# A change to a kernel

A Trainium2 kernel in raw Bass. Each change is traced through the code before it is run; then its result is given, and at the end why.

## The inputs

From the reference program:

~~~python
D_MODEL = 1024
BATCH = 1
SEQ = 1024
DEPTH = 1
N_META = 16
BLOCK = 128
SB_HEADS = 8
SB_HEAD_DIM = 64
SB_WIDTH = SB_HEADS * SB_HEAD_DIM
HG_HEADS = 4
HG_EXPAND = 128
HG_HEAD_DIM = 128
HG_F_WIDTH = HG_HEADS * HG_EXPAND
HG_WIDTH = HG_HEADS * HG_HEAD_DIM
MIX_WIDTH = SB_WIDTH + HG_WIDTH
IN_WIDTH = 3 * SB_WIDTH + 2 * HG_F_WIDTH + 2 * HG_WIDTH
D_FF = -(-8 * D_MODEL // (3 * 256)) * 256
RMS_EPS = 1e-6
kernel_name = "hymba_stickbreak_hgrn2_hybrid"
_drawn_inputs = setup_inputs
def setup_inputs(seed: int = 0) -> dict:
    key = jax.random.key(seed)
    ks = jax.random.split(key, 16)
    f32 = jnp.float32
    nrm = lambda k, shape, s: jax.random.normal(k, shape, f32) * s
    return {
        "x": nrm(ks[0], (BATCH, SEQ, D_MODEL), 1.0),
        "meta_tokens": nrm(ks[1], (N_META, D_MODEL), 1.0),
        "norm1_g": 1.0 + nrm(ks[2], (DEPTH, D_MODEL), 0.02),
        "w_in": nrm(ks[3], (DEPTH, D_MODEL, IN_WIDTH), D_MODEL ** -0.5),
        "sb_norm_g": 1.0 + nrm(ks[4], (DEPTH, SB_WIDTH), 0.02),
        "hg_norm_g": 1.0 + nrm(ks[5], (DEPTH, HG_WIDTH), 0.02),
        "hg_lb_logits": nrm(ks[6], (DEPTH + 1, HG_F_WIDTH), 0.5),
        "w_out": nrm(ks[7], (DEPTH, MIX_WIDTH, D_MODEL), MIX_WIDTH ** -0.5),
        "norm2_g": 1.0 + nrm(ks[8], (DEPTH, D_MODEL), 0.02),
        "w_gate": nrm(ks[9], (DEPTH, D_MODEL, D_FF), D_MODEL ** -0.5),
        "w_up": nrm(ks[10], (DEPTH, D_MODEL, D_FF), D_MODEL ** -0.5),
        "w_down": nrm(ks[11], (DEPTH, D_FF, D_MODEL), D_FF ** -0.5),
        "final_norm_g": 1.0 + nrm(ks[12], (D_MODEL,), 0.02),
    }
def setup_inputs(seed=0):
    import zlib
    import numpy as np
    out = dict(_drawn_inputs(seed))
    spreads = {}
    factors = {'sb_norm_g': 4.888, 'hg_norm_g': 7.726, 'norm2_g': 4.975, 'final_norm_g': 2.889}
    for name, (base, spread) in spreads.items():
        noise = np.random.default_rng([zlib.crc32(name.encode()), seed]).standard_normal(out[name].shape)
        drawn = base * np.exp(spread * noise) if base else spread * noise
        out[name] = __import__('jax').numpy.asarray(drawn.astype(out[name].dtype))
    for name, factor in factors.items():
        out[name] = (out[name] * factor).astype(out[name].dtype)
    return out
~~~

## The kernel

This version passes the check below. Parts that the changes do not touch are left out, as marked.

~~~python
import concourse.bass as bass
from concourse import mybir
from contextlib import ExitStack
F32 = mybir.dt.float32
F32R = mybir.dt.float32r
BF16 = mybir.dt.bfloat16
I32 = mybir.dt.int32
ALU = mybir.AluOpType
ACT = mybir.ActivationFunctionType
P = 128
D = 1024
SEQ = 1024
META = 16
L = SEQ + META
KT = D // P
TT = SEQ // P
SB_HEADS, SB_DIM = 8, 64
HG_HEADS, HG_DIM = 4, 128
SB_WIDTH = SB_HEADS * SB_DIM
HG_WIDTH = HG_HEADS * HG_DIM
SBQ, SBK, SBV, HGQ, HGF, HGI, HGG = (512 * n for n in range(7))
# ... lines 22 to 24 left out
SB_SCALE = SB_DIM ** -0.5
MASKED = -1e30
CW = 256
CHUNK = KT * CW
HALF = 512
UNIT = 4
LEVELS = [1, 2, 4, 8, 16, 32, 64]
class Signal:
    def __init__(self, sem, credit=0):
        self.sem, self.credit = sem, credit
    def done(self, n):
# ... lines 36 to 63 stand in the diff
    CHUNKS.append((("A", _j), 0, USE[_j - 1, "b2"] if _j else None))
    if _j < 5:
        CHUNKS.append((("B", _j), 1, USE[_j - 1, "g1"] if _j else None))
    elif _j == 6:
        CHUNKS.append((("B", _j), 1, USE[5, "q1"]))
# ... lines 69 to 79 stand in the diff
    w_in_v = w_in[0].rearrange("(k p) n -> p k n", p=P)
    w_out_v = w_out[0].rearrange("(k p) n -> p k n", p=P)
# ... lines 82 to 85 left out
    with ctx:
        def sb(name, shape, dt=F32, stack=ctx):
            return stack.enter_context(nc.sbuf_tensor(name, shape, dt))
        def signal(name, credit=0):
            return Signal(ctx.enter_context(nc.semaphore(name)), credit)
        ident = sb("ident", [P, P])
        ident_bf = sb("ident_bf", [P, P], BF16)
        hidden_bf = sb("hidden_bf", [P, P], BF16)
        ones = sb("ones", [P, P])
        ones_pair = sb("ones_pair", [P, 2])
        level_mask = sb("level_mask", [P, len(LEVELS), P // 2])
        gain = sb("gain", [P, D])
        small = sb("small", [P, 96])
        sbg, hgg = small[:, 0:4], small[:, 4:8]
# ... lines 100 to 103 left out
        eps = small[:, 38:39]
        root, inv = small[:, 40:56], small[:, 56:72]
        table_load = small[:, 72:73]
        meta_decay = sb("meta_decay", [P, 2 * META])
        meta_rows = sb("meta_rows", [META, P])
        act_hi = sb("a_hi", [P, KT, L], F32R)
        act_lo = sb("a_lo", [P, KT, L], F32R)
# ... lines 111 to 115 left out
        U = UNIT * P
        with ExitStack() as heads:
# ... lines 118 to 124 stand in the diff
                    x_in = mixed
                    x_meta = sb("x_meta", [META, D], stack=first)
                    x_norm = sb("x_norm", [P, 2, D], stack=first)
# ... lines 128 to 137 left out
                fac = {h: sb(f"fac{h}", [P, U // (2 * h), 4], stack=hg) for h in LEVELS[1:]}
                total = sb("total", [P, UNIT], stack=hg)
                scores = sb("scores", [P, U], stack=hg)
# ... lines 141 to 152 stand in the diff
                h_norm = sb("h_norm", [P, 2, D], stack=n2s)
                h_sq = sb("h_sq", [P, 2, D], stack=n2s)
            f_hi = sb("f_hi", [P, 2, 2, SEQ], F32R, stack=ff)
# ... lines 156 to 160 left out
        ps = ctx.enter_context(nc.psum_tensor("ps", [P, 8 * HALF], F32))
        def bank(n, w=HALF, rows=P):
            return ps[0:rows, n * HALF:n * HALF + w]
        X_PARTS = [slice(0, HALF), slice(HALF, SEQ)]
# ... lines 165 to 167 left out
        UNITS = [(h, half) for h in range(HG_HEADS) for half in range(2)]
        slots = [(w_hi[:, 0], w_lo[:, 0]), (w_hi[:, 1], w_lo[:, 1]), (d_hi[:], d_lo[:])]
        def out_bank(c, t):
            return 4 + t % (2 if c == 3 else 4)
        def ffn_tile(n, first=False):
            if first:
                return (n % 2, n // 2) + ((6, 4), (7, 5), (0, 1), (2, 3))[n]
# ... lines 175 to 182 stand in the diff
                nc.tensor.matmul(psum, wh, al, start=False, stop=False)
                last = nc.tensor.matmul(psum, wl, ah, start=False, stop=k == KT - 1)
            return last
        def natural_group(slot, cols, psum, order=range(KT), before_last=None):
# ... lines 187 to 196 left out
        eps_set, bounds, fills = signal("eps_set"), signal("bounds"), signal("fills")
        x_came = [signal(f"x_came{t}") for t in range(TT + 1)]
        w_came, w_high, w_low = signal("w_came"), signal("w_high"), signal("w_low")
        p_done, p_evac = signal("p_done"), signal("p_evac")
        g_silu = signal("g_silu")
# ... lines 202 to 214 left out
        h_scaled, h_mixed = signal("h_scaled"), signal("h_mixed")
        z_done = signal("z_done")
# ... lines 217 to 223 stand in the diff
        s_mixed = signal("s_mixed")
        m_hi, m_lo = signal("m_hi"), signal("m_lo")
# ... lines 226 to 239 left out
        class Norm:
# ... lines 241 to 247 left out
            def cols(self, t, rows):
                return META_COLS if rows == META else bass.ts(t, P)
            def stats(self, act, t, s, rows=P):
                act.wait_ge(self.normed.sem, self.normed.free(t + 1))
                nc.scalar.activation(self.square[0:rows, s], self.src(t, s, rows), ACT.Square,
                                     accum_out=ssq[0:rows, s:s + 1]).then_inc(self.summed.sem, 1)
# ... lines 254 to 288 left out
        def load_chunk(sp, name):
# ... lines 290 to 294 left out
            if kind == "O":
                parts = [(dst, w_out_v[:, :, j * CW:(j + 1) * CW])]
            elif kind == "B" and j >= 4:
                parts = [(dst, w_in_v[:, :, SBQ + (j - 4) * P:SBQ + (j - 2) * P])]
            else:
                two = {"A": (HGF, HGI), "B": (HGQ, HGG)}[kind] if j < 4 else (SBK, SBV)
                parts = [(dst[:, :, b * P:(b + 1) * P], w_in_v[:, :, c + j % 4 * P:c + (j % 4 + 1) * P])
                         for b, c in enumerate(two)]
            for d, src in parts:
                sp.dma_start(d, src).then_inc(w_came.sem, 16 if len(parts) == 2 else 32)
# ... lines 305 to 317 left out
        def low_chunk(dve, name, part=None):
# ... lines 319 to 322 left out
            if part != 0:
                last.then_inc(w_low.sem, 1)
        def slot_of(name):
# ... lines 326 to 356 stand in the diff
                    a = part * HALF + c * P
# ... lines 358 to 364 stand in the diff
            part = 0 if kind == "bm" else int(u[-1])
            cols = THIRDS[part] if kind in "ab" else X_PARTS[part]
            w = cols.stop - cols.start
            act.wait_ge(p_done.sem, p_done.done(n + 1))
            if kind == "a" and j < 4:
                nc.scalar.activation(bf[:, par, cols], bank(b, w), ACT.Sigmoid)
                last = nc.scalar.activation(bk[:, par, cols], bank(b, w), ACT.Sigmoid, scale=-1.0)
            elif kind == "a":
                own = min(cols.stop, SEQ) - cols.start
                last = nc.scalar.activation(bf[:, par, META + cols.start:META + cols.start + own],
                                            bank(b, own), ACT.Copy)
                if own < w:
                    last = nc.scalar.activation(bf[:, par, 0:META], bank(b, w)[:, own:], ACT.Copy)
# ... lines 378 to 384 stand in the diff
                if j >= 2 and not part:
                    act.wait_ge(h_mixed.sem, h_mixed.done(2 * (j - 1)))
                if j == 1 and not part:
                    act.wait_ge(n1.normed.sem, n1.normed.done(TT + 1))
                last = nc.scalar.activation(gate_buf[par][:, cols], bank(b), ACT.Sigmoid)
            last.then_inc(p_evac.sem, 1)
        def right(ap, h):
            return ap.rearrange("p (b two j) -> p b two j", two=2, j=h)[:, :, 1, :]
        def unit_scores(pe, n):
            head, half = UNITS[n]
            par = head % 2
            pe.wait_ge(tree.sem, tree.done(8 * n + 8))
            pe.wait_ge(started.sem, started.done(n + 1 if half == 0 else n))
# ... lines 398 to 401 left out
            if half == 0 and head:
                pe.wait_ge(h_scaled.sem, h_scaled.done(2 * head))
# ... lines 404 to 426 left out
        def unit_outputs(pe, n):
            head, half = UNITS[n]
# ... lines 429 to 449 left out
        def meta_transpose(pe, head):
            pe.wait_ge(meta_k.sem, meta_k.done(2 * head + 2))
            if head:
                pe.wait_ge(advanced.sem, advanced.done(8 * head))
# ... lines 454 to 460 stand in the diff
                j = h + 1
                if h >= 0:
# ... lines 463 to 592 left out
        def recurrence_vector(dve):
# ... lines 594 to 651 left out
            def prepare(j):
                par = j % 2
                dve.wait_ge(p_evac.sem, p_evac.done(USE[j, "a2"] + 1))
# ... lines 655 to 665 left out
                nc.vector.tensor_tensor(meta_decay[:, META:], bk[:, par, SEQ:L], meta_decay[:, 0:META],
                                        ALU.mult).then_inc(meta_k.sem, 1)
                dve.wait_ge(p_evac.sem, p_evac.done(USE[j, "q1"] + 1))
                tree_steps(dve, 2 * j)
            dve.wait_ge(fills.sem, 1)
            for h in range(-1, HG_HEADS):
# ... lines 672 to 691 left out
                for half in range(2):
                    if j < HG_HEADS:
                        n = USE[j, f"g{half}"]
                        g = gate_buf[j % 2][:, X_PARTS[half]]
                        dve.wait_ge(p_evac.sem, p_evac.done(n + 1))
                        nc.vector.tensor_tensor(g, g, bank(bank_of(n)), ALU.mult).then_inc(g_silu.sem, 1)
                if h >= 0:
# ... lines 699 to 824 stand in the diff
            act.wait_ge(p_done.sem, p_done.done(len(USES)))
            nc.scalar.activation(tok_hi[:, t, X_PARTS[half]], mixed[:, t, X_PARTS[half]], ACT.Copy)\
                .then_inc(m_hi.sem, 1)
        def split_vector(dve, t, half):
# ... lines 829 to 925 stand in the diff
                for t in range(TT):
# ... lines 927 to 934 left out
                def load(c, j, before):
# ... lines 936 to 939 left out
                    else:
                        src = w_gate_v if c == "g" else w_up_v
                        sp.dma_start(w_raw[:].rearrange("p (k n) -> p k n", k=KT),
                                     src[:, :, bass.ts(j, CW)]).then_inc(came[c].sem, 16)
# ... lines 944 to 963 left out
            def _(pool):
                pool.dma_start(gain[:], norm1_g[0:1, :].to_broadcast([P, D])).then_inc(gain1.sem, 16)
                nc.gpsimd.memset(ident[:], 0.0).then_inc(filled.sem, 1)
# ... lines 967 to 969 left out
                with nc.allow_non_contiguous_dma(reason="a gain for each partition"):
                    for dst, src in ((sbg, sb_g[0]), (hgg, hg_g[0]), (logit0, lb_logits[0]), (logit1, lb_logits[1])):
                        pool.dma_start(dst, src.rearrange("(t p) -> p t", p=P)).then_inc(consts.sem, 16)
# ... lines 973 to 975 left out
                nc.gpsimd.memset(hidden_bf[:], 0.0).then_inc(filled.sem, 1)
# ... lines 977 to 993 left out
                pool.wait_ge(n1.turned.sem, n1.turned.done(TT + 1))
# ... lines 995 to 1001 stand in the diff
                    pool.dma_start(h_res[:, t, :], x2[t * P:(t + 1) * P, :]).then_inc(x_back.sem, 16)
                pool.wait_ge(n2.normed.sem, n2.normed.done(TT))
                pool.dma_start(gain[:], final_g.rearrange("(a n) -> a n", a=1).to_broadcast([P, D]))\
# ... lines 1005 to 1011 stand in the diff
                    n1.stats(act, t, t % 2, rows_of(t))
# ... lines 1013 to 1028 left out
                nc.scalar.activation(one_minus, one_x, ACT.Sigmoid).then_inc(bounds.sem, 1)
                evacuate(act, 0, "b1")
                high_chunk(act, ("B", 0))
                evacuate(act, 0, "a2")
# ... lines 1033 to 1039 stand in the diff
                high_chunk(act, ("O", 2), (o_proj, TT))
                high_chunk(act, ("O", 3), (o_proj, 2 * TT))
# ... lines 1042 to 1058 left out
                def groups(j, par, first=False):
                    for n in range(4):
                        ft, th, g_bank, _ = ffn_tile(n, first)
                        act.wait_ge(gu_done.sem, gu_done.done(4 * j + (n + 1)))
                        nc.scalar.activation(silu[:, n % 2], bank(g_bank), ACT.Sigmoid).then_inc(gate_sig.sem, 1)
# ... lines 1064 to 1085 left out
                for t in range(TT):
# ... lines 1087 to 1092 left out
                    nc.scalar.activation(std[:, t % 2:t % 2 + 1], ssq[:, t % 2:t % 2 + 1], ACT.Sqrt,
                                         scale=1.0 / D, bias=eps).then_inc(e_root.sem, 1)
# ... lines 1095 to 1100 stand in the diff
                dve.sem_inc(n2.lo.sem, 4)
                dve.wait_ge(gain1.sem, 16)
                def scale(t):
# ... lines 1104 to 1119 left out
                low_part(TT)
                dve.wait_ge(bounds.sem, 3)
# ... lines 1122 to 1129 stand in the diff
                    dve.wait_ge(o_proj.sem, o_proj.done(TT * c + t + 1))
                    h = h_res[:, t, c * CW:(c + 1) * CW]
# ... lines 1132 to 1216 left out
            def _(pe):
# ... lines 1218 to 1220 left out
                for step in (0, 1, 2, 3, "a0", 4, 5, "b0", 6, 7, "a1", 8, "b1", "a2", "b2"):
                    if isinstance(step, int):
                        n1.transposes(pe, step, step % 2, rows_of(step))
                    else:
                        tiles = min(TT + 1, -(-THIRDS[int(step[1])].stop // P))
                        pe.wait_ge(n1.lo.sem, n1.lo.done(2 * tiles))
# ... lines 1227 to 1238 left out
                def out_group(c, t):
# ... lines 1240 to 1242 left out
                    if t == 0:
                        pe.wait_ge(w_low.sem, w_low.done(CHUNK_NO["O", c] + 1))
# ... lines 1245 to 1262 stand in the diff
                            pe.wait_ge(low["g"].sem, 1)
                            pe.wait_ge(n2.lo.sem, n2.lo.done(8))
# ... lines 1265 to 1273 left out
                pe.wait_ge(n2.lo.sem, n2.lo.done(2 * TT))
# ... lines 1275 to 1316 left out
def kernel(**inputs):
# ... lines 1318 to 1323 left out
    for name in _INS:
        a = _np.ascontiguousarray(inputs[name])
        arrays[f"in_{name}_dram"] = a
        args.append(nc.dram_tensor(f"in_{name}_dram", a.shape, _mybir.dt.from_np(a.dtype), kind="ExternalInput").ap())
    for i, (shape, dtype) in enumerate(_OUTS):
        dt = _mybir.dt.from_np(_np.dtype(dtype))
        args.append(nc.dram_tensor(f"out_{i}_dram", shape, dt, kind="ExternalOutput").ap())
# ... lines 1331 to 1333 left out
~~~

## The check

Each version is built for the chip and then run in the instruction-level simulator with its race detector on. The run must end, and the outputs must be finite and agree with the reference within bounds. A version can fail by a data race, a semaphore race, a deadlock, NaN or inf, wrong values, a read of memory that it has not written, or a refusal by the build. The simulator fills memory that was never written with NaN and refuses most reads of bytes that still belong to an earlier tile.

## Change 1, to the kernel above

~~~diff
--- before.py
+++ after.py
@@ -36,28 +36,27 @@
         return n + self.credit
     def free(self, n):
         return n
+CUTS = {0: [0, 144], 1: [0, 272], 2: [0, 400], 3: [0, 272, 528], 4: [0, 272, 656], 5: [0, 400, 784],
+        6: [0, 400, 912], 7: [0, 272, 656, 1040]}
+PIECES = []
+for _row in range(4 * TT):
+    _cuts = CUTS[_row % TT]
+    for _lo, _hi in reversed(list(zip(_cuts, _cuts[1:]))):
+        PIECES.append((_row // TT, _row % TT, _lo, _hi, _cuts[-1], _row % 2))
+PER_PAIR = len(PIECES) // 4
 def key_tiles(lo, hi):
-    tiles = [(META + P * j, P, j) for j in range(TT) if lo <= META + P * j < hi]
-    return tiles + ([(0, META, TT)] if lo == 0 else [])
-PIECES = []
-for _unit in range(4 * TT * 2):
-    _pair, _blk, _par = _unit // 16, _unit // 2 % 8, _unit % 2
-    _w = META + P * (_blk + 1)
-    for _lo, _hi in ([(0, _w)] if _w <= 2 * HALF else [(META + HALF, _w), (0, META + HALF)]):
-        PIECES.append((_pair, _blk, _par, _lo, _hi, _w, _unit % 2))
-PER_PAIR = len(PIECES) // 4
-GROUPS = []
-for _n, (_pair, _blk, _par, _lo, _hi, _w, _u) in enumerate(PIECES):
-    _t = key_tiles(_lo, _hi)
-    for _a in range(0, len(_t), 4):
-        GROUPS.append((_n, _t[_a:_a + 4], _hi == _w and _a == 0, _lo == 0 and _a + 4 >= len(_t)))
-GROUPS_OF = [[g for g, x in enumerate(GROUPS) if x[0] == n] for n in range(len(PIECES))]
-HALF_ENDS = [max(n for n, pc in enumerate(PIECES) if pc[0] == e // 2 and pc[1] == 4 * (e % 2) + 3) for e in range(8)]
+    tiles = [(META + P * j, j) for j in range(TT) if lo <= META + P * j < hi]
+    return tiles + ([(0, TT)] if lo == 0 else [])
+def last_piece(row):
+    return max(n for n, pc in enumerate(PIECES) if pc[0] * TT + pc[1] == row)
+HALF_ENDS = [last_piece(TT * (e // 2) + 4 * (e % 2) + 3) for e in range(8)]
 HEAD_USES = ["a0", "a1", "a2", "b0", "b1", "b2", "bt0", "bt1", "bm", "q0", "q1", "g0", "g1"]
 PAIR_USES = HEAD_USES[:11]
+LATE_USES = ["a0", "a1", "a2", "q0", "b0", "b1", "b2", "bt0", "bt1", "bm", "q1"]
 THIRDS = [slice(0, 352), slice(352, 704), slice(704, L)]
 FIRST_USES = ["a0", "b0", "a1", "b1", "a2", "b2"] + HEAD_USES[6:]
-USES = [(j, u) for j in range(8) for u in (FIRST_USES if j == 0 else HEAD_USES if j < 4 else PAIR_USES)]
+USES = [(j, u) for j in range(8) for u in (FIRST_USES if j == 0 else HEAD_USES if j < 4 else
+                                 PAIR_USES if j == 4 else LATE_USES)]
 USE = {ju: n for n, ju in enumerate(USES)}
 CHUNKS = []
 for _j in range(8):
@@ -69,11 +68,17 @@
 CHUNKS += [(("O", 0), 0, USE[7, "b2"]), (("O", 1), 1, USE[7, "q1"])]
 CHUNK_NO = {c[0]: n for n, c in enumerate(CHUNKS)}
 CHUNK_NO["O", 2], CHUNK_NO["O", 3] = len(CHUNKS), len(CHUNKS) + 1
-FILL = {0: "a0", 1: "a1", 3: "a2", 5: "b0", 6: "b1", 7: "b2", 8: "bt0", 9: "bt1", 10: "bm", 12: "q0", 14: "q1"}
-NORM_AT = {}
-for _e, _n in enumerate(HALF_ENDS[:7]):
-    NORM_AT[_n + (4 if _e % 2 == 0 else 3)] = (_e, "sums")
-    NORM_AT[_n + (6 if _e % 2 == 0 else 5)] = (_e, "spread")
+FIRST_FILL = {2: ["b0.0"], 3: ["b0.1"], 4: ["b1.0"], 5: ["b1.1"], 6: ["b2.0"], 7: ["b2.1"], 8: ["bt0"],
+              9: ["bt1", "bm"], 10: ["q1.0"], 11: ["q1.1"]}
+LATER_FILL = {2: ["a0.0"], 3: ["a0.1"], 4: ["a1.0"], 5: ["a1.1"], 6: ["a2.0"], 7: ["a2.1", "q0.0"], 8: ["q0.1"],
+              9: ["b0.0", "b0.1"], 10: ["b1.0", "b1.1"], 11: ["b2.0", "b2.1"], 12: ["bt0", "bt1"],
+              13: ["bm", "q1.0"], 14: ["q1.1"]}
+FILL = {}
+for _pair, _fill in enumerate((FIRST_FILL, LATER_FILL, LATER_FILL)):
+    for _m, _parts in _fill.items():
+        FILL[_pair * PER_PAIR + _m] = [(5 + _pair, _part) for _part in _parts]
+SUMS_AT = {n + 2: e for e, n in enumerate(HALF_ENDS[:7])}
+SPREAD_AT = {n + 4: e for e, n in enumerate(HALF_ENDS[:7])}
 def hybrid_layer(nc, x, meta, norm1_g, w_in, sb_g, hg_g, lb_logits, w_out, norm2_g,
                  w_gate, w_up, w_down, final_g, out):
     x2, out2 = x[0], out[0]
@@ -118,7 +123,8 @@
             mixed = sb("mixed", [P, KT, SEQ], stack=heads)
             bq = sb("bq", [P, 2, SEQ], stack=heads)
             bf = sb("bf", [P, 2, L], stack=heads)
-            bv = sb("bv", [P, 2, (TT + 1) * P], stack=heads)
+            bv = sb("bv", [P, 2, L], stack=heads)
+            bv_meta = sb("bv_meta", [P, 2, P], stack=heads)
             with ExitStack() as hg:
                 bk = sb("bk", [P, 2, L], stack=hg)
                 with ExitStack() as first:
@@ -141,12 +147,10 @@
                 kd_nat = sb("kd_nat", [P, U], stack=hg)
                 state = sb("state", [P, UNIT + 1, P], stack=hg)
             with ExitStack() as at:
-                beta = sb("beta", [P, 2, L], stack=at)
-                later = sb("later", [P, 2, L], stack=at)
-                probs = sb("probs", [P, 2, L], stack=at)
-                probs_t = sb("probs_t", [P, 3, HALF], stack=at)
-                squares = sb("squares", [P, HALF], stack=at)
-                spread = sb("spread", [P, HALF], stack=at)
+                beta = sb("beta", [P, 2, 2, L], stack=at)
+                probs = sb("probs", [P, 2, 2, L], stack=at)
+                probs_t = sb("probs_t", [P, 2, HALF], stack=at)
+        squares, spread = gain[:, 0:HALF], gain[:, HALF:2 * HALF]
         gate_buf = (g_even[:], gain[:])
         with ExitStack() as ff:
             with ExitStack() as n2s:
@@ -175,8 +179,8 @@
             return n // 2, n % 2, 2 * (n % 2), 2 * (n % 2) + 1
         def ffn_slot(c, first=False):
             return slots[{"g": 2, "u": 0, "d": 1}[c] if not first else {"g": 0, "u": 1}[c]]
-        def turned_group(weights, tile, cols, psum, a_hi=act_hi, a_lo=act_lo):
-            for k in range(KT):
+        def turned_group(weights, tile, cols, psum, a_hi=act_hi, a_lo=act_lo, steps=range(KT)):
+            for k in steps:
                 c = slice(k * CW + tile * P, k * CW + tile * P + P)
                 wh, wl, ah, al = weights[0][:, c], weights[1][:, c], a_hi[:, k, cols], a_lo[:, k, cols]
                 nc.tensor.matmul(psum, wh, ah, start=k == 0, stop=False)
@@ -217,7 +221,7 @@
         beta_done, sig_done = signal("beta_done"), signal("sig_done")
         scanned, w_done = signal("scanned"), signal("w_done")
         t_done = signal("t_done")
-        pt_even, pt_odd = signal("pt_even"), signal("pt_odd")
+        pt_first, pt_second = signal("pt_first"), signal("pt_second")
         av_done, av_evac = signal("av_done"), signal("av_evac")
         s_square, s_sum, s_root = signal("s_square"), signal("s_sum"), signal("s_root")
         s_inv, s_wide, s_spread = signal("s_inv"), signal("s_wide"), signal("s_spread")
@@ -326,31 +330,33 @@
             return name[1] % 2 if name[0] == "O" else "AB".index(name[0])
         def bank_of(n):
             return (5, 7)[n % 2] if USES[n][0] < 5 else 7
-        def project(pe, j, u):
+        def project(pe, j, u, piece=None):
             n = USE[j, u]
             b, par, kind = bank_of(n), j % 2, u.rstrip("012")
             part = 0 if kind == "bm" else int(u[-1])
             cols = THIRDS[part] if kind in "ab" else X_PARTS[part]
             w = cols.stop - cols.start
-            back = 2 if USES[n][0] < 5 else 1
-            if n >= back:
-                pe.wait_ge(p_evac.sem, p_evac.done(n - back + 1))
-                if j == 5 and u == "a0":
-                    pe.wait_ge(p_evac.sem, p_evac.done(n))
-            if u in ("a0", "a1") and 0 < j < 5:
-                pe.wait_ge(g_silu.sem, g_silu.done(2 * j - 1 + part))
-            if kind in "ab":
-                pe.wait_ge(w_low.sem, w_low.done(CHUNK_NO["A", j] + 1))
-            if kind in "qg":
-                pe.wait_ge(w_low.sem, w_low.done(CHUNK_NO["B", j if j < 4 else j - j % 2] + 1))
+            steps = range(KT) if piece is None else range(KT // 2 * piece, KT // 2 * (piece + 1))
+            if not piece:
+                back = 2 if USES[n][0] < 5 else 1
+                if n >= back:
+                    pe.wait_ge(p_evac.sem, p_evac.done(n - back + 1))
+                    if j == 5 and u == "a0":
+                        pe.wait_ge(p_evac.sem, p_evac.done(n))
+                if u in ("a0", "a1") and 0 < j < 5:
+                    pe.wait_ge(g_silu.sem, g_silu.done(2 * j - 1 + part))
+                if kind in "ab":
+                    pe.wait_ge(w_low.sem, w_low.done(CHUNK_NO["A", j] + 1))
+                if kind in "qg":
+                    pe.wait_ge(w_low.sem, w_low.done(CHUNK_NO["B", j if j < 4 else j - j % 2] + 1))
             if kind == "a":
-                last = turned_group(slots[0], 0, cols, bank(b, w))
+                last = turned_group(slots[0], 0, cols, bank(b, w), steps=steps)
             elif kind == "b":
-                last = turned_group(slots[0], 1, cols, bank(b, w))
+                last = turned_group(slots[0], 1, cols, bank(b, w), steps=steps)
             elif kind == "q":
-                last = turned_group(slots[1], 0 if j < 4 else j % 2, cols, bank(b))
+                last = turned_group(slots[1], 0 if j < 4 else j % 2, cols, bank(b), steps=steps)
             elif kind == "g":
-                last = turned_group(slots[1], 1, cols, bank(b))
+                last = turned_group(slots[1], 1, cols, bank(b), steps=steps)
             elif kind == "bt":
                 pe.wait_ge(p_evac.sem, p_evac.done(USE[j, "b2"] + 1))
                 for c in range(UNIT):
@@ -358,7 +364,8 @@
                     last = nc.tensor.transpose(bank(b)[:, c * P:(c + 1) * P], bv[:, par, a:a + P], ident[:])
             else:
                 last = nc.tensor.transpose(bank(b, P, META), bv[:, par, META_COLS], ident[:])
-            last.then_inc(p_done.sem, 1)
+            if piece != 0:
+                last.then_inc(p_done.sem, 1)
         def evacuate(act, j, u):
             n = USE[j, u]
             b, par, kind = bank_of(n), j % 2, u.rstrip("012")
@@ -378,7 +385,7 @@
             elif kind in ("b", "bt"):
                 last = nc.scalar.activation(bv[:, par, cols], bank(b, w), ACT.Copy)
             elif kind == "bm":
-                last = nc.scalar.activation(bv[0:META, par, SEQ:], bank(b, P, META), ACT.Copy)
+                last = nc.scalar.activation(bv_meta[0:META, par], bank(b, P, META), ACT.Copy)
             elif kind == "q":
                 last = nc.scalar.activation(bq[:, par, cols], bank(b), ACT.Copy)
             else:
@@ -454,7 +461,7 @@
             nc.tensor.transpose(bank(6, P, META), meta_decay[:, META:], ident[:]).then_inc(meta_turned.sem, 1)
         def meta_growth(pe, head):
             pe.wait_ge(meta_nat.sem, meta_nat.done(head + 1))
-            nc.tensor.matmul(bank(6, P), meta_rows[:], bv[0:META, head % 2, SEQ:],
+            nc.tensor.matmul(bank(6, P), meta_rows[:], bv_meta[0:META, head % 2],
                              start=True, stop=True).then_inc(meta_grown.sem, 1)
         def recurrence_tensor(pe):
             for h in range(-1, HG_HEADS):
@@ -699,126 +706,122 @@
                     if h == HG_HEADS - 1:
                         dve.wait_ge(g_silu.sem, g_silu.done(2 * HG_HEADS))
                     finish(2 * h + 1)
-        NP, NG = len(PIECES), len(GROUPS)
-        def fill_of(n):
-            pair, m = n // PER_PAIR, n % PER_PAIR
-            if pair == 3 or m not in FILL or (pair == 0 and FILL[m] in ("a0", "a1", "a2", "b0")):
-                return None
-            return 5 + pair, FILL[m]
-        NORM_ORDER = [NORM_AT[n] for n in sorted(NORM_AT)]
+        NP = len(PIECES)
+        def filling(n, place):
+            parts = FILL.get(n, [])
+            for j, part in parts[place:place + 1]:
+                u, _, piece = part.partition(".")
+                yield j, u, int(piece) if piece else None
+        def tiles_of(n):
+            return key_tiles(PIECES[n][2], PIECES[n][3])
         def attention_tensor(pe):
             def score(n):
-                pair, b, par, lo, hi, width, buf = PIECES[n]
-                rows, kv = slice(64 * par, 64 * par + 64), pair % 2
-                if n % PER_PAIR == 0:
+                pair, b, lo, hi, width, buf = PIECES[n]
+                kv, w = pair % 2, hi - lo
+                if b == 0:
+                    pe.wait_ge(p_evac.sem, p_evac.done(USE[4 + pair, "q0" if pair else "q1"] + 1))
+                if b == 4 and hi == width and pair:
                     pe.wait_ge(p_evac.sem, p_evac.done(USE[4 + pair, "q1"] + 1))
-                for a in range(lo, hi, HALF):
-                    z = min(a + HALF, hi)
-                    c, e = max(a, width - P), min(z, width)
-                    at_ = 2 * (n % 2) * HALF + a - lo
-                    last = nc.tensor.matmul(ps[:, at_:at_ + z - a], bq[rows, kv, b * P:(b + 1) * P],
-                                            bf[rows, kv, a:z], start=True, stop=c >= e)
-                    if c < e:
-                        last = nc.tensor.matmul(ps[:, at_ + c - a:at_ + e - a], ident_bf[:],
-                                                hidden_bf[:, c - (width - P):e - (width - P)],
+                if n >= 2:
+                    pe.wait_ge(sig_done.sem, 2 * (n - 1))
+                if n - 4 in SUMS_AT:
+                    pe.wait_ge(s_root.sem, SUMS_AT[n - 4] + 1)
+                if n - 2 in SUMS_AT:
+                    head_norm_tensor(pe, SUMS_AT[n - 2], "sums", bank(n % 2)[:, HALF - 8:HALF])
+                for par in range(2):
+                    rows = slice(64 * par, 64 * par + 64)
+                    last = nc.tensor.matmul(bank(2 * par + n % 2, w), bq[rows, kv, b * P:(b + 1) * P],
+                                            bf[rows, kv, lo:hi], start=True, stop=hi < width)
+                if hi == width:
+                    for par in range(2):
+                        last = nc.tensor.matmul(bank(2 * par + n % 2, w)[:, w - P:w], ident_bf[:], hidden_bf[:],
                                                 start=False, stop=True)
                 last.then_inc(z_done.sem, 1)
-            def turn(g):
-                n, tiles, _, _ = GROUPS[g]
-                if g >= 2:
-                    copied = (pt_even, pt_odd)[g % 2]
-                    pe.wait_ge(copied.sem, copied.done(g // 2))
-                for j, (col, _, _) in enumerate(tiles):
-                    last = nc.tensor.transpose(bank((4, 6)[g % 2])[:, j * P:(j + 1) * P],
-                                               probs[:, PIECES[n][6], col:col + P], ident[:])
-                last.then_inc(t_done.sem, 1)
-            def values(g):
-                n, tiles, begin, end = GROUPS[g]
-                pair, b, par = PIECES[n][:3]
-                copied = (pt_even, pt_odd)[g % 2]
-                pe.wait_ge(copied.sem, copied.done(g // 2 + 1))
+            def turn(n):
+                buf = PIECES[n][5]
+                for par, copied in ((0, pt_first), (1, pt_second)):
+                    pe.wait_ge(w_done.sem, 2 * n + par + 1)
+                    if n:
+                        pe.wait_ge(copied.sem, n)
+                    if par and n - 1 in SPREAD_AT:
+                        pe.wait_ge(s_mixed.sem, SPREAD_AT[n - 1] + 1)
+                    for i, (col, _) in enumerate(tiles_of(n)):
+                        last = nc.tensor.transpose(bank(4 + 2 * par)[:, i * P:(i + 1) * P],
+                                                   probs[:, par, buf, col:col + P], ident[:])
+                    last.then_inc(t_done.sem, 1)
+            def values(n):
+                pair, b, lo, hi, width, _ = PIECES[n]
+                tiles = tiles_of(n)
+                pe.wait_ge(pt_first.sem, n + 1)
+                pe.wait_ge(pt_second.sem, n + 1)
                 e = 2 * pair + b // 4
-                if begin and par == 0 and b % 4 == 0 and e:
+                if hi == width and b % 4 == 0 and e:
                     pe.wait_ge(av_evac.sem, av_evac.done(e))
-                dst = ps[64 * par:64 * par + 64, 5 * HALF + (b % 4) * P:5 * HALF + (b % 4 + 1) * P]
-                for j, (_, rows, t) in enumerate(tiles):
-                    a = t * P + par * SB_DIM
-                    last = nc.tensor.matmul(dst, bv[0:rows, pair % 2, a:a + SB_DIM],
-                                            probs_t[0:rows, g % 3, j * P:(j + 1) * P],
-                                            start=begin and j == 0, stop=end and j == len(tiles) - 1)
-                if end and par == 1 and b % 4 == 3:
+                for i, (_, t) in enumerate(tiles):
+                    for par in range(2):
+                        v = bv_meta[:, pair % 2, par * SB_DIM:(par + 1) * SB_DIM] if t == TT else \
+                            bv[:, pair % 2, t * P + par * SB_DIM:t * P + (par + 1) * SB_DIM]
+                        dst = ps[64 * par:64 * par + 64, 5 * HALF + (b % 4) * P:5 * HALF + (b % 4 + 1) * P]
+                        last = nc.tensor.matmul(dst, v, probs_t[:, par, i * P:(i + 1) * P],
+                                                start=hi == width and i == 0, stop=lo == 0 and i == len(tiles) - 1)
+                if lo == 0 and b % 4 == 3:
                     last.then_inc(av_done.sem, 1)
+            project(pe, HG_HEADS + 1, "q0")
             pe.wait_ge(h_mixed.sem, h_mixed.done(2 * HG_HEADS))
             score(0)
             score(1)
-            project(pe, HG_HEADS + 1, "b0")
             for n in range(NP):
-                pe.wait_ge(w_done.sem, w_done.done(n + 1))
-                for i, g in enumerate(GROUPS_OF[n]):
-                    turn(g)
-                    if i == 0 and n + 2 < NP:
-                        score(n + 2)
-                    if g >= 2:
-                        values(g - 2)
-                    if i == 0 and fill_of(n):
-                        bank7_free(pe, n)
-                        project(pe, *fill_of(n))
-                    if i == 0 and n in NORM_AT:
-                        bank7_free(pe, n, True)
-                        head_norm_tensor(pe, *NORM_AT[n])
-            values(NG - 2)
-            values(NG - 1)
-        def steps_before(n, step):
-            return sum(1 for m, (e, st) in NORM_AT.items() if m < n and st == step)
-        def bank7_free(pe, n, norm=False):
-            if norm:
-                done = [USE[f] for m in range(n + 1) if (f := fill_of(m))]
-                if done:
-                    pe.wait_ge(p_evac.sem, p_evac.done(max(done) + 1))
-            a, b = steps_before(n, "sums"), steps_before(n, "spread")
-            if a:
-                pe.wait_ge(s_root.sem, s_root.done(a))
-            if b:
-                pe.wait_ge(s_mixed.sem, s_mixed.done(b))
-        def head_norm_tensor(pe, e, step):
+                if n:
+                    values(n - 1)
+                turn(n)
+                for f in filling(n, 0):
+                    project(pe, *f)
+                if n in SPREAD_AT:
+                    pe.wait_ge(pt_second.sem, n + 1)
+                    head_norm_tensor(pe, SPREAD_AT[n], "spread", bank(6))
+                if n + 2 < NP:
+                    score(n + 2)
+                for f in filling(n, 1):
+                    project(pe, *f)
+            values(NP - 1)
+        def head_norm_tensor(pe, e, step, psum):
             if step == "sums":
                 pe.wait_ge(s_square.sem, s_square.done(e + 1))
                 for c in range(UNIT):
-                    last = nc.tensor.matmul(bank(7)[:, 2 * c:2 * c + 2], squares[:, c * P:(c + 1) * P],
+                    last = nc.tensor.matmul(psum[:, 2 * c:2 * c + 2], squares[:, c * P:(c + 1) * P],
                                             ones_pair[:], start=True, stop=True)
                 last.then_inc(s_sum.sem, 1)
             else:
                 pe.wait_ge(s_wide.sem, s_wide.done(e + 1))
                 for c in range(UNIT):
-                    last = nc.tensor.matmul(bank(7)[:, c * P:(c + 1) * P], spread[:, c * P:(c + 1) * P], ident[:],
+                    last = nc.tensor.matmul(psum[:, c * P:(c + 1) * P], spread[:, c * P:(c + 1) * P], ident[:],
                                             start=True, stop=True)
                 last.then_inc(s_spread.sem, 1)
-        def head_norm_scalar(act, e, step):
-            if step == "sums":
-                act.wait_ge(s_sum.sem, s_sum.done(e + 1))
-                if e:
-                    act.wait_ge(s_inv.sem, s_inv.done(e))
-                nc.scalar.activation(root[:, 8:16], bank(7, 8), ACT.Sqrt, scale=1.0 / SB_DIM, bias=eps)\
-                    .then_inc(s_root.sem, 1)
-        def head_norm_vector(dve, e, step):
-            if step == "sums":
-                dve.wait_ge(s_root.sem, s_root.done(e + 1))
-                if e:
-                    dve.wait_ge(s_spread.sem, s_spread.done(e))
-                nc.vector.reciprocal(inv[:, 8:16], root[:, 8:16]).then_inc(s_inv.sem, 1)
-                dve.wait_ge(s_inv.sem, s_inv.done(e + 1))
-                nc.vector.tensor_copy(spread[:].rearrange("p (c t) -> p c t", c=2 * UNIT),
-                                      inv[:, 8:16].unsqueeze(2).to_broadcast([P, 2 * UNIT, SB_DIM]))\
-                    .then_inc(s_wide.sem, 1)
-            else:
-                m = mixed[:, e // 2, X_PARTS[e % 2]]
-                dve.wait_ge(s_spread.sem, s_spread.done(e + 1))
-                dve.wait_ge(av_evac.sem, av_evac.done(e + 1))
-                nc.vector.scalar_tensor_tensor(m, m, sbg[:, e // 2:e // 2 + 1], bank(7), ALU.mult, ALU.mult)\
-                    .then_inc(s_mixed.sem, 1)
+        def head_norm_scalar(act, e, psum):
+            act.wait_ge(s_sum.sem, s_sum.done(e + 1))
+            if e:
+                act.wait_ge(s_inv.sem, s_inv.done(e))
+            nc.scalar.activation(root[:, 8:16], psum, ACT.Sqrt, scale=1.0 / SB_DIM, bias=eps)\
+                .then_inc(s_root.sem, 1)
+        def head_norm_widen(dve, e):
+            dve.wait_ge(s_root.sem, s_root.done(e + 1))
+            if e:
+                dve.wait_ge(s_spread.sem, s_spread.done(e))
+            nc.vector.reciprocal(inv[:, 8:16], root[:, 8:16]).then_inc(s_inv.sem, 1)
+            dve.wait_ge(s_inv.sem, s_inv.done(e + 1))
+            nc.vector.tensor_copy(spread.rearrange("p (c t) -> p c t", c=2 * UNIT),
+                                  inv[:, 8:16].unsqueeze(2).to_broadcast([P, 2 * UNIT, SB_DIM]))\
+                .then_inc(s_wide.sem, 1)
+        def head_norm_finish(dve, e, psum):
+            m = mixed[:, e // 2, X_PARTS[e % 2]]
+            dve.wait_ge(s_spread.sem, s_spread.done(e + 1))
+            dve.wait_ge(av_evac.sem, av_evac.done(e + 1))
+            nc.vector.scalar_tensor_tensor(m, m, sbg[:, e // 2:e // 2 + 1], psum, ALU.mult, ALU.mult)\
+                .then_inc(s_mixed.sem, 1)
         SPLITS = [(4 + t, half) for t in range(4) for half in range(2)] + \
             [(t, half) for t in range(4) for half in range(2)]
-        SPLIT_AT = {3 * PER_PAIR - 3 + n + (4 if n == 14 else 0): SPLITS[n] for n in range(15)}
+        SPLIT_AT = {3 * PER_PAIR + 1 + i: SPLITS[2 * i:2 * i + 2] for i in range(7)}
+        SPLIT_AT[3 * PER_PAIR + 10] = SPLITS[14:15]
         def split_scalar(act, t, half):
             if t < 4:
                 act.wait_ge(s_mixed.sem, s_mixed.done(2 * t + half + 1))
@@ -829,97 +832,91 @@
             dve.wait_ge(m_hi.sem, m_hi.done(SPLITS.index((t, half)) + 1))
             nc.vector.tensor_tensor(tok_lo[:, t, X_PARTS[half]], mixed[:, t, X_PARTS[half]],
                                     tok_hi[:, t, X_PARTS[half]].bitcast(F32), ALU.subtract).then_inc(m_lo.sem, 1)
-        CHUNK_AT = {8: ("A", 6), 15: ("B", 6), PER_PAIR + 8: ("A", 7), 2 * PER_PAIR + 8: ("O", 0)}
+        CHUNK_AT = {10: ("A", 6), PER_PAIR: ("B", 6), PER_PAIR + 12: ("A", 7), 2 * PER_PAIR + 12: ("O", 0)}
         def attention_scalar(act):
             def sigmoids(n):
-                pair, b, par, lo, hi, width, buf = PIECES[n]
-                z = bank(2 * (n % 2), hi - lo)
+                pair, b, lo, hi, width, buf = PIECES[n]
+                w, row = hi - lo, TT * pair + b
                 act.wait_ge(z_done.sem, z_done.done(n + 1))
-                if n >= 2:
-                    act.wait_ge(w_done.sem, w_done.done(n - 1))
-                nc.scalar.activation(beta[:, buf, lo:hi], z, ACT.Sigmoid, scale=-SB_SCALE)\
-                    .then_inc(beta_done.sem, 1)
-                nc.scalar.activation(z, z, ACT.Sigmoid, scale=SB_SCALE).then_inc(sig_done.sem, 1)
+                if hi == width and row >= 2:
+                    act.wait_ge(t_done.sem, t_done.done(2 * last_piece(row - 2) + 2))
+                    act.wait_ge(w_done.sem, w_done.done(2 * last_piece(row - 2) + 2))
+                for par in range(2):
+                    nc.scalar.activation(beta[:, par, buf, lo:hi], bank(2 * par + n % 2, w), ACT.Sigmoid,
+                                         scale=-SB_SCALE).then_inc(beta_done.sem, 1)
+                for par in range(2):
+                    nc.scalar.activation(probs[:, par, buf, lo:hi], bank(2 * par + n % 2, w), ACT.Sigmoid,
+                                         scale=SB_SCALE).then_inc(sig_done.sem, 1)
             def out_evac(e):
                 act.wait_ge(av_done.sem, av_done.done(e + 1))
                 if e:
                     act.wait_ge(s_sum.sem, s_sum.done(e))
-                nc.scalar.activation(squares[:], bank(5), ACT.Square).then_inc(s_square.sem, 1)
+                nc.scalar.activation(squares, bank(5), ACT.Square).then_inc(s_square.sem, 1)
                 nc.scalar.activation(mixed[:, e // 2, X_PARTS[e % 2]], bank(5), ACT.Copy).then_inc(av_evac.sem, 1)
-            def group(g):
-                if g % 2 == 0:
-                    w = P * len(GROUPS[g][1])
-                    act.wait_ge(t_done.sem, t_done.done(g + 1))
-                    nc.scalar.activation(probs_t[:, g % 3, 0:w], bank(4, w), ACT.Copy).then_inc(pt_even.sem, 1)
+            def evacuate_filled(n, place):
+                for j, u, piece in filling(n, place):
+                    if piece != 0:
+                        evacuate(act, j, u)
+            evacuate(act, HG_HEADS + 1, "q0")
             act.wait_ge(h_mixed.sem, h_mixed.done(2 * HG_HEADS))
             sigmoids(0)
             sigmoids(1)
-            evacuate(act, HG_HEADS + 1, "b0")
             for n in range(NP):
-                busy = fill_of(n) is not None
-                group(GROUPS_OF[n][0])
+                w = P * len(tiles_of(n))
+                act.wait_ge(t_done.sem, t_done.done(2 * n + 1))
+                nc.scalar.activation(probs_t[:, 0, 0:w], bank(4, w), ACT.Copy).then_inc(pt_first.sem, 1)
+                evacuate_filled(n, 0)
                 if n + 2 < NP:
                     sigmoids(n + 2)
-                if busy:
-                    evacuate(act, *fill_of(n))
-                if n in NORM_AT:
-                    head_norm_scalar(act, *NORM_AT[n])
-                for g in GROUPS_OF[n][1:]:
-                    group(g)
+                if n in SUMS_AT:
+                    head_norm_scalar(act, SUMS_AT[n], bank(n % 2)[:, HALF - 8:HALF])
+                evacuate_filled(n, 1)
                 if n - 1 in HALF_ENDS:
                     out_evac(HALF_ENDS.index(n - 1))
                 for part in range(2):
                     if n - part in CHUNK_AT:
                         high_chunk(act, CHUNK_AT[n - part], None, part)
-                if n in SPLIT_AT:
-                    split_scalar(act, *SPLIT_AT[n])
+                for t, half in SPLIT_AT.get(n, []):
+                    split_scalar(act, t, half)
             out_evac(7)
         def attention_vector(dve):
             def weigh(n):
-                pair, b, par, lo, hi, width, buf = PIECES[n]
-                dve.wait_ge(beta_done.sem, beta_done.done(n + 1))
-                if hi == width:
-                    src, dst, begin = beta[:, buf, lo + 1:hi], later[:, buf, lo:hi - 1], 1.0
-                else:
-                    dve.wait_ge(scanned.sem, scanned.done(n))
-                    src, dst = beta[:, buf, lo + 1:hi + 1], later[:, buf, lo:hi]
-                    begin = later[:, buf, hi:hi + 1]
-                nc.vector.tensor_tensor_scan(dst[:, ::-1], src[:, ::-1],
-                                             ones[:, 0:1].to_broadcast([P, src.shape[-1]]),
-                                             begin, ALU.mult, ALU.mult).then_inc(scanned.sem, 1)
-                dve.wait_ge(scanned.sem, scanned.done(n + 1))
-                older = [m for m in range(n) if PIECES[m][6] == buf and PIECES[m][:3] != PIECES[n][:3]]
-                if older:
-                    dve.wait_ge(t_done.sem, t_done.done(GROUPS_OF[older[-1]][-1] + 1))
-                dve.wait_ge(sig_done.sem, sig_done.done(n + 1))
-                nc.vector.tensor_tensor(probs[:, buf, lo:hi], bank(2 * (n % 2), hi - lo),
-                                        later[:, buf, lo:hi], ALU.mult).then_inc(w_done.sem, 1)
-            def group(g):
-                if g % 2 == 1:
-                    w = P * len(GROUPS[g][1])
-                    dve.wait_ge(t_done.sem, t_done.done(g + 1))
-                    nc.vector.tensor_copy(probs_t[:, g % 3, 0:w], bank(6, w)).then_inc(pt_odd.sem, 1)
+                pair, b, lo, hi, width, buf = PIECES[n]
+                for par in range(2):
+                    c = beta[:, par, buf, lo:hi][:, ::-1]
+                    dve.wait_ge(beta_done.sem, beta_done.done(2 * n + par + 1))
+                    if hi == width:
+                        begin = 1.0
+                    else:
+                        dve.wait_ge(scanned.sem, scanned.done(2 * (n - 1) + par + 1))
+                        begin = beta[:, par, buf, hi:hi + 1]
+                    nc.vector.tensor_tensor_scan(c, c, ones[:, 0:1].to_broadcast([P, hi - lo]),
+                                                 begin, ALU.mult, ALU.mult).then_inc(scanned.sem, 1)
+                end = min(hi, width - 1)
+                for par in range(2):
+                    dve.wait_ge(scanned.sem, scanned.done(2 * n + par + 1))
+                    dve.wait_ge(sig_done.sem, sig_done.done(2 * n + par + 1))
+                    p_ = probs[:, par, buf, lo:end]
+                    nc.vector.tensor_tensor(p_, p_, beta[:, par, buf, lo + 1:end + 1], ALU.mult)\
+                        .then_inc(w_done.sem, 1)
             dve.wait_ge(h_mixed.sem, h_mixed.done(2 * HG_HEADS))
-            nc.vector.memset(later[:], 0.0).then_inc(fills.sem, 1)
-            dve.wait_ge(fills.sem, 2)
             weigh(0)
             weigh(1)
             for n in range(NP):
-                busy = fill_of(n) is not None
-                group(GROUPS_OF[n][0])
-                if busy and n + 2 < NP:
+                w = P * len(tiles_of(n))
+                dve.wait_ge(t_done.sem, t_done.done(2 * n + 2))
+                nc.vector.tensor_copy(probs_t[:, 1, 0:w], bank(6, w)).then_inc(pt_second.sem, 1)
+                if n - 1 in SUMS_AT:
+                    head_norm_widen(dve, SUMS_AT[n - 1])
+                if n in SPREAD_AT:
+                    head_norm_finish(dve, SPREAD_AT[n], bank(6))
+                if n + 2 < NP:
                     weigh(n + 2)
-                for g in GROUPS_OF[n][1:]:
-                    group(g)
-                if not busy and n + 2 < NP:
-                    weigh(n + 2)
-                if n in NORM_AT:
-                    head_norm_vector(dve, *NORM_AT[n])
                 for part in range(2):
                     if n - 2 - part in CHUNK_AT:
                         low_chunk(dve, CHUNK_AT[n - 2 - part], part)
-                if n in SPLIT_AT:
-                    split_vector(dve, *SPLIT_AT[n])
+                for t, half in SPLIT_AT.get(n, []):
+                    split_vector(dve, t, half)
         with nc.Block() as blk:
             @blk.sync
             def _(sp):
@@ -995,7 +992,7 @@
                 for h in LEVELS[1:]:
                     last = nc.gpsimd.memset(fac[h][:], 1.0)
                 last.then_inc(fills.sem, 1)
-                pool.wait_ge(h_mixed.sem, h_mixed.done(2 * HG_HEADS))
+                pool.wait_ge(s_mixed.sem, s_mixed.done(8))
                 pool.dma_start(gain[:], norm2_g[0:1, :].to_broadcast([P, D])).then_inc(gain2.sem, 16)
                 pool.wait_ge(av_evac.sem, av_evac.done(8))
                 for t in range(TT):
@@ -1005,7 +1002,7 @@
                     .then_inc(gain3.sem, 16)
             @blk.scalar
             def _(act):
-                act.wait_ge(eps_set.sem, 1)
+                act.wait_ge(eps_set.sem, 2)
                 nc.scalar.activation(table_load, eps, ACT.Sqrt)
                 def stats(t):
                     act.wait_ge(x_came[t].sem, 16)
@@ -1033,7 +1030,7 @@
                 evacuate(act, 0, "b2")
                 recurrence_scalar(act)
                 attention_scalar(act)
-                head_norm_scalar(act, 7, "sums")
+                head_norm_scalar(act, 7, bank(7, 8))
                 for t, half in SPLITS[15:]:
                     split_scalar(act, t, half)
                 high_chunk(act, ("O", 1))
@@ -1095,6 +1092,7 @@
             @blk.vector
             def _(dve):
                 nc.vector.memset(eps, EPS).then_inc(eps_set.sem, 1)
+                nc.vector.memset(bv_meta[:], 0.0).then_inc(eps_set.sem, 1)
                 dve.sem_inc(n1.normed.sem, 2)
                 dve.sem_inc(n1.lo.sem, 4)
                 dve.sem_inc(n2.normed.sem, 2)
@@ -1122,8 +1120,8 @@
                 low_chunk(dve, ("B", 0))
                 recurrence_vector(dve)
                 attention_vector(dve)
-                head_norm_vector(dve, 7, "sums")
-                head_norm_vector(dve, 7, "spread")
+                head_norm_widen(dve, 7)
+                head_norm_finish(dve, 7, bank(7))
                 for t, half in SPLITS[15:]:
                     split_vector(dve, t, half)
                 def add(c, t):
@@ -1245,18 +1243,19 @@
                     if n >= 4:
                         pe.wait_ge(o_add.sem, o_add.done(n - 1 if c == 3 and t >= 2 else n - 3))
                     natural_group(c % 2, TOKEN_TILES[t], bank(out_bank(c, t), CW), order).then_inc(o_proj.sem, 1)
-                pe.wait_ge(pt_even.sem, (NG + 1) // 2)
+                pe.wait_ge(pt_first.sem, NP)
+                pe.wait_ge(pt_second.sem, NP)
                 pe.wait_ge(m_lo.sem, 15)
                 pe.wait_ge(av_evac.sem, 8)
                 for c in range(4):
                     for t in range(TT):
                         if c == 0 and t == 1:
-                            head_norm_tensor(pe, 7, "sums")
+                            head_norm_tensor(pe, 7, "sums", bank(7, 8))
                         if c == 0 and t == 3:
                             pe.wait_ge(s_mixed.sem, 8)
                         out_group(c, t)
                         if c == 0 and t == 1:
-                            head_norm_tensor(pe, 7, "spread")
+                            head_norm_tensor(pe, 7, "spread", bank(7))
                         if c == 3 and t >= 2:
                             n2.transposes(pe, t - 2, t % 2)
                         if c == 3 and t == 6:
~~~

### Trace

1. Hunks in order.
- Constants: `PIECES` from `CUTS`, `key_tiles`, `last_piece`, `HALF_ENDS`, `LATE_USES`, `FILL`, `SUMS_AT`, `SPREAD_AT`.
- SBUF: `bv` narrows to L, new `bv_meta`, `beta`/`probs` [P,2,2,L], `later` gone, `probs_t` 2 slots, `squares`/`spread` inside `gain`.
- `turned_group(steps)`, `project(piece)`: half groups in bank 7.
- `evacuate` "bm" and `meta_growth` use `bv_meta`.
- Attention on all three engines rewritten: scores banks 0-3, turns 4 and 6, values 5, fills 7; sums in banks 0/1 columns 504-511, spread in 6.
- `SPLIT_AT`, `CHUNK_AT` moved; gain2 DMA waits `s_mixed` 8; `eps_set` 2; output phase waits `pt_first`, `pt_second`.

2. Tables. Rows give 1,1,1,2,2,2,2,3 pieces, so `PER_PAIR` = 14, NP = 56. `HALF_ENDS` = 4,13,18,27,32,41,46,55. `SUMS_AT` keys 6,15,20,29,34,43,48; `SPREAD_AT` keys 8,17,22,31,36,45,50. The widest piece, (400,912), is 512 columns with 4 tiles; (0,400) has 3 tiles plus meta. All fit one bank.

3. Space. Printed and inferable bytes: constants and `gain` 8456, `act_hi`/`act_lo` 66560, weights about 40960 (`w_raw`, `w_hi`, `w_lo`; shapes inferred from slots), heads 32768+8192+8320+8320+1024 = 58624, `at` 33280+4096 = 37376. That is 211376+600 = 211976 against about 212,800. The old form was 209672, so `g_even` (4096 B) cannot also lie outside `hg`, else the old version would not fit. Lines 111 to 115 are left out; about 800 bytes remain. Moving `squares` and `spread` into `gain` saves 4096. No overflow is shown, though the margin is thin.

4. Fill order. p_done and p_evac count by `USES`. Pair 0 fills j=5: q0 at the start, b0 at n=2,3, b1 4,5, b2 6,7, bt0 8, bt1 and bm 9, q1 10,11. `LATE_USES` has a0,a1,a2,q0,b0..bm,q1: the same order, given a0-a2 in the recurrence (left out; the old exclusion list skipped exactly them). Later pairs: a 2-7, q0 at 7 (second place) and 8, b 9-11, bt 12, bm and q1.0 at 13, q1.1 at 14, which is the next pair's m=0; no key collides. A half group opens with `start=k == 0`, closes at k=7, and only fills touch bank 7 between. Piece 0 takes all waits and piece 1 alone increments, matching `if piece != 0` on the Scalar side. Bank 7 is guarded by the previous p_evac.

5. Is q0 of j=5 evacuated too early, before the `h_mixed` wait? It overwrites `bq[:, 1, 0:512]`, head 3's query. PE issues it after `recurrence_tensor`, whose `unit_scores` waited `tree.done(8 * n + 8)` through n=7, so the tree reads of `bq` precede p_done. Other readers are left out; none is shown unordered.

6. Weights. A6 needs b2 of j=5 (n=7), high at n=10,11, low at 12,13, used at 16. B6 needs q1 of j=5 (n=11), high 14,15, low 16,17, used at 21. A7: b2 at n=39-14=25, high 26,27, low 28,29, used at 30. O0: b2 of j=7 at n=39, high 40. Each producer iteration precedes its consumer; no cycle.

7. Scores to sigmoids. score(n) waits `sig_done` 2*(n-1): both sigmoids of piece n-2, which used the same banks, are finished. par 0 and par 1 are different row tiles but go to banks 2*par+n%2, so the row-tile rule for one bank (the Trainium skill, PSUM) is not offended. z_done rides the last matmul, and that skill states MATMULs complete in order.

8. beta and probs. Row r reuses row r-2's buffer; at `hi == width` Scalar waits t_done and w_done of `2 * last_piece(row - 2) + 2`. For n+2=2 that is t_done 2 and w_done 2, from turn(0) and weigh(0), neither needing Scalar's sigmoids(2). Closed without a cycle. Is the scan in place sound? Output and input share every address and order; the lower piece starts from `beta[:, par, buf, hi:hi+1]` after `scanned` 2(n-1)+par+1.

9. The last column: `end = min(hi, width - 1)` leaves probs[width-1] as the bare sigmoid, where the old `later` was zero at first. Later pairs in the old code met stale `later` there (width 144 after 1040), so that column cannot have depended on a zero factor; the diagonal must be hidden, sigmoid(-1e30·scale) = 0. Other columns get the product of strictly later betas, as before.

10. Turns. turn(n) waits w_done 2n+par+1 and pt_first/pt_second n, so banks 4 and 6 are drained. `probs_t` has one slot per head: Scalar overwrites it after t_done 2n+1, on a transpose issued after values(n-1); matmuls complete in order, so those reads are finished. The second half follows t_done 2n+2 likewise.

11. Meta values. The meta tile transposes columns 0-127, so `probs_t` rows 16-127 hold token weights; `bv_meta` must be zero there. `nc.vector.memset(bv_meta[:], 0.0).then_inc(eps_set.sem, 1)`, Scalar waits 2, then writes rows 0-15; PE reads after p_evac or pt_first. For pair 1, bm at n=9 precedes pt_first 15, which values(14) waits; ScalarE is strict FIFO (the Trainium skill, PSUM). bv tiles come the same way. The next bm into that half, at n=27, follows pair 0's values(13) at n=14.

12. Sums in a score bank. e=0: act at n=5 squares; score(8) waits sig_done 14 and s_square 1, writes bank 0 columns 504-511, then piece 8 writes 400 columns. Could a 512-wide piece crush them? The hosting pieces are 8,17,22,31,36,45,50, widths 400 or 256. The score's start clears bits only, not data (the Trainium skill, PSUM). Scalar reads after z_done 9; score(10) waits `s_root`. DVE widens at n=7.

13. Spread: n=8, PE waits pt_second 9 and s_wide 1, writes bank 6; DVE, after its copy, waits s_spread and finishes; turn(9)'s second half waits s_mixed 1. Before the spread PE does bt0, needing only b2's evacuation from Scalar iteration 7. No cycle. n=17 needs out_evac(1) at act n=14, before sums at PE n=15.

14. Values in bank 5: start only on a row's first tile for each 64-partition half; rows run in sequence, so cleared bits belong to finished columns. e's first write waits av_evac e, given by Scalar at the end of n=5 for values(5) at n=6.

15. Tail. Splits at 43-49 give 14 and 52 the fifteenth, matching `m_lo` 15; (2,1) needs s_mixed 6 (n=45), (3,0) needs 7 (n=50). p_done of all uses arrives at n=42. Sums 7 in bank 7: score(47) already waited q1's evacuation; t=3 writes bank 7 after s_mixed 8. Banks 4, 5, 6 are covered by the pt and av_evac waits.

16. `gain` reuse: attention's writers wait `h_mixed` 8 after gate use; the gain2 DMA waits `s_mixed` 8, after PE's last read of `spread`. Pool's x loads come after that, and PE reaches that finish without any o_add, since n>=4 is the first such wait. No deadlock.

17. Weighing: no fault is established. The riskiest new access is the sums pair sharing a score bank, closed by `if n - 4 in SUMS_AT` with its `s_root` wait. The remaining doubt is SBUF space and left-out recurrence lines. The forecast is a pass.

Verdict before the run: it passes the check (chance of passing: 77 in 100).

### Result

The version passed the check. It also gave the right result on a Trainium2 chip.

## Why change 1 passed

A near version failed with a data race:

~~~text
PsumBankConflict: PSUM bank conflict (core 0): Activation READ(ps) and the earlier PE WRITE(ps) both use PSUM bank 0, partitions 0-31, and nothing orders them: the earlier instruction is PE instruction #1989 and engine Activation is only synchronized with PE instructions through #1985.
Prior Instruction I-6057 :  PE Matmult out=[dt.float32@ps_set+510:[[4096, 128], [1, 2]]] in=[dt.float32@ones_pair_set:[[2, 128], [1, 2]], dt.float32@gain_set+384:[[1024, 128], [1, 128]]] start_tensor_calc=True stop_tensor_calc=True tile_size=(128, 128) tile_position=(0, 0)  update:S[s_sum]++1
[cut]
~~~

From that version to this one:

~~~diff
--- before.py
+++ after.py
@@ -727,4 +727,6 @@
                 if n - 4 in SUMS_AT:
                     pe.wait_ge(s_root.sem, SUMS_AT[n - 4] + 1)
+                if n - 2 in SUMS_AT:
+                    head_norm_tensor(pe, SUMS_AT[n - 2], "sums", bank(n % 2)[:, HALF - 8:HALF])
                 for par in range(2):
                     rows = slice(64 * par, 64 * par + 64)
@@ -780,6 +782,4 @@
                 if n + 2 < NP:
                     score(n + 2)
-                if n in SUMS_AT:
-                    head_norm_tensor(pe, SUMS_AT[n], "sums", bank(n % 2)[:, HALF - 8:HALF])
                 for f in filling(n, 1):
                     project(pe, *f)
~~~

The riskiest place is the sums matmuls borrowing columns 504-511 of a score bank. `score(n)` writes bank `n % 2`, and ScalarE reads that bank once `act.wait_ge(z_done.sem, z_done.done(n + 1))` is met. In this version `head_norm_tensor(pe, SUMS_AT[n - 2], "sums", ...)` stands before the score matmuls. `last.then_inc(z_done.sem, 1)` rides a later matmul, and the PSUM page says matmuls complete in program order, so the sums are finished too.

The near version issued them after `score(n + 2)`, so after the increment that releases `sigmoids(n + 2)` on the same bank, because (n + 2) % 2 = n % 2. The message names the write: `ps_set+510` is the fourth pair, 504 + 6, read from `gain_set+384`, the last quarter of `squares`. ScalarE is synchronized only through #1985, and 1985 + 4 = 1989 fits four sums matmuls after the last score matmul. The reader is likely a sigmoid; the message does not name it. Disjoint columns do not help: the rule, by that page, goes by bank and quadrant.

On the other side `if n - 4 in SUMS_AT` holds `score(n)` until the Sqrt has read the sums.

The trace in hindsight. The forecast was right. Step 12 decided it: it placed the sums before the score's matmuls, with ScalarE reading after `z_done` 9. Step 17 credited only the `s_root` wait, which guards the next score; placing the sums ahead of `z_done` is what the near version lacked.

Step 4 is false in "skipped exactly them": the old exclusion list also holds `"b0"`. Step 11 is false in "The next bm into that half, at n=27": that one, j=6, goes to half 0; the next into half 1 is j=7 at n=41, after `values(27)` at n=28.

Step 3 guessed the weights from left-out lines; the build settles that the space suffices. Steps 4 and 5 leaned on left-out recurrence lines; the passing run supports them.

To carry over. When a small matmul borrows columns of a PSUM bank whose main result is released to another engine by a semaphore, check that it is issued before the matmul carrying that increment, or only after PE has waited for that engine's reads of the bank, or that the engine also waits for the small matmul before it reads the bank; and check that the bank's next writer after both waits for the borrowed columns to be read.
